# A change to a kernel

A Trainium2 kernel in raw Bass. Each change is traced through the code before it is run; then its result is given, and at the end why.

## The inputs

From the reference program:

~~~python
D_MODEL = 1024
BATCH = 1
SEQ = 256
DEPTH = 2
HEAD_DIM = 64
ROT_DIM = HEAD_DIM // 4
ROPE_THETA = 500000.0
NORM_EPS = 1e-6
Q_BLOCK = 128
D_FF = 2816
NEG_INF = -1e30
A_GROUPS = 4
A_CHUNK = 128
A_WIDTH = A_GROUPS * HEAD_DIM
B_HEADS = 12
B_KV_HEADS = 3
B_WIDTH = B_HEADS * HEAD_DIM
B_KV_WIDTH = B_KV_HEADS * HEAD_DIM
CMP_LEN = 32
CMP_STRIDE = 16
CMP_HIDDEN = 256
SLC_BLOCK = 64
SLC_TOPN = 8
WINDOW = 512
N_BRANCH = 3
FORCE_SCORE = 1e4
C_HEADS = 8
C_WIDTH = C_HEADS * HEAD_DIM
IDX_HEADS = 4
IDX_DIM = 32
IDX_ROT = IDX_DIM // 4
DSA_TOPK = 256
D_HEADS = 8
D_WIDTH = D_HEADS * HEAD_DIM
MOBA_BLOCK = 256
MOBA_TOPK = 3
EVEN_SPLITS = (2 * A_WIDTH, B_WIDTH) + (B_KV_WIDTH,) * 6 + (B_HEADS * N_BRANCH,)
ODD_SPLITS = (C_WIDTH, HEAD_DIM, HEAD_DIM, IDX_HEADS * IDX_DIM, IDX_DIM, IDX_HEADS, D_WIDTH, D_WIDTH, D_WIDTH)
EVEN_IN = sum(EVEN_SPLITS)
ODD_IN = sum(ODD_SPLITS)
MIX_OUT = A_WIDTH + B_WIDTH
N_EVEN = (DEPTH + 1) // 2
N_ODD = DEPTH // 2
DEPTH_2 = 1
def setup_inputs(seed=0):
    out = dict(first_inputs(seed))
    for name, value in second_inputs(seed + 1).items():
        if name != "x":
            out[name + "_2"] = value
    return out
def setup_inputs(seed=0):
    import zlib
    import numpy as np
    out = dict(_drawn_inputs(seed))
    spreads = {}
    factors = {'ev_cmp_pos_k': 4.312,
     'g_mix_2': 3.409,
     'w1_2': 3.445,
     'w2_2': 3.109,
     'a0_2': 3.999,
     'k_k_2': 62.1,
     'k_a_2': 2.902,
     'lnx_g_2': 58.16,
     'lnx_b_2': 40.218,
     'b_rgate_2': 34.49,
     'b_igate_2': 18.587,
     'g_ffn_2': 2.749,
     'b_rg_2': 6.04,
     'b_re_2': 27.786,
     'g_final_2': 28.014,
     'conv_b_2': 7.695,
     'b_ada_f_2': 3.105}
    for name, (base, spread) in spreads.items():
        noise = np.random.default_rng([zlib.crc32(name.encode()), seed]).standard_normal(out[name].shape)
        drawn = base * np.exp(spread * noise) if base else spread * noise
        out[name] = jnp.asarray(drawn.astype(out[name].dtype))
    for name, factor in factors.items():
        out[name] = (out[name] * factor).astype(out[name].dtype)
    return out
~~~

## The kernel

This version passes the check below. Parts that the changes do not touch are left out, as marked.

~~~python
from contextlib import ExitStack
import numpy as np
import concourse.bass as bass
from concourse import mybir
ALU = mybir.AluOpType
ACT = mybir.ActivationFunctionType
F32 = mybir.dt.float32
F32R = mybir.dt.float32r
I32 = mybir.dt.int32
U32 = mybir.dt.uint32
AX = mybir.AxisListType
P = 128
T = 256
D = 1024
NEG = -1e30
RING = 4
SLOT = 2048
SPLIT_TAGS = {a + b for a in ("f1_0", "f2_0", "f1_1", "f2_1", "moe") for b in "gud"} | {"evin", "odin", "win2"}
NAR = 30400
SRING = 5
UNITS = {"ffn": 11, "moe": 32}
def slot_order():
    o = []
    def units(tag, n):
        for u in range(n):
            o.extend([(tag + "g", u), (tag + "u", u), (tag + "d", u)])
    units("f1_0", 11)
    o.extend([("evin", g, a) for g in range(5) for a in range(2)])
    o.extend([("cmpk", 0), ("cmpk", 1), ("cmpv", 0), ("cmpv", 1)])
    o.extend([("evout", g) for g in range(4)])
    units("f2_0", 11)
    units("f1_1", 11)
    o.extend([("odin", g, a) for g in range(5) for a in range(2)])
    o.extend([("odout", g) for g in range(4)])
    units("f2_1", 11)
    o.extend([("ada", g) for g in range(32)])
    o.extend([("win2", g) for g in range(18)])
    o.extend([("pb", g) for g in range(2)] + [("pa", g) for g in range(2)])
    o.extend([("wout2", g) for g in range(4)])
    units("moe", 32)
    return o
COLS = [
# ... lines 43 to 50 left out
CONSTS = [
# ... lines 52 to 54 left out
def offsets(spec):
    at, out = 0, {}
    for n, w in spec:
        out[n] = (at, w)
        at += w
    return out, at
COFF, NCOL = offsets(COLS)
KOFF, NCON = offsets(CONSTS)
def const_array():
    a = np.zeros((P, NCON), np.float32)
    def put(n, v):
        o, w = KOFF[n]
        a[:v.shape[0], o:o + w] = v.reshape(v.shape[0], w)
# ... lines 68 to 93 left out
    def __init__(self, sem=None, val=None):
        self.sem, self.val, self.used = sem, val, False
class Prog:
    ENG = ("pe", "act", "dve", "pool", "sp")
    def __init__(self, nc, ctx):
        self.nc = nc
        self.q = {e: [] for e in self.ENG}
        self.sem = {e: ctx.enter_context(nc.semaphore("s_" + e)) for e in self.ENG}
        self.last = {e: None for e in self.ENG}
    def op(self, e, fn, after=(), chain=None):
        t = Tok(self.sem[e])
        after = [a for a in flat(after) if a is not None]
        if (chain if chain is not None else e in ("act", "dve", "pool")) and self.last[e] is not None:
            after.append(self.last[e])
        for a in after:
            a.used = True
        self.q[e].append((fn, after, t, 1))
        if fn is not None:
            self.last[e] = t
        return t
    def dma(self, e, fn, sem, val, after=()):
        t = Tok(sem, val)
        after = [a for a in flat(after) if a is not None]
        for a in after:
            a.used = True
        self.q[e].append((fn, after, t, 16))
        return t
# ... lines 121 to 143 left out
def flat(x):
    if x is None or isinstance(x, Tok):
        return [x] if x is not None else []
    out = []
    for y in x:
        out += flat(y)
    return out
def build(nc, W, S, K, XI, POS, OUT):
    with ExitStack() as ctx:
        def sb(name, shape, dt=F32):
            return ctx.enter_context(nc.sbuf_tensor(name, shape, dt))
# ... lines 155 to 158 left out
        cols = sb("cols", [P, NCOL])
        cons = sb("cons", [P, NCON])
        XT = sb("XT", [P, 8, T])
        SQ = sb("SQ", [P, 8, T])
        RS = sb("RS", [P, T])
        pos = sb("pos", [P, 2], I32)
        small = sb("small", [P, 512])
        with ExitStack() as c2:
            AR = c2.enter_context(nc.sbuf_tensor("AR", [P, NAR], F32))
        with ExitStack() as c2:
            HH = c2.enter_context(nc.sbuf_tensor("HH", [P, 8, T], F32R))
            HL = c2.enter_context(nc.sbuf_tensor("HL", [P, 8, T], F32R))
            AH = c2.enter_context(nc.sbuf_tensor("AH", [P, 4, T], F32R))
            AL = c2.enter_context(nc.sbuf_tensor("AL", [P, 4, T], F32R))
            AF = c2.enter_context(nc.sbuf_tensor("AF", [P, 4, T], F32))
            WGAP = c2.enter_context(nc.sbuf_tensor("WGAP", [P, NAR - 7168 - SRING * 4096], F32))
            WH = c2.enter_context(nc.sbuf_tensor("WH", [P, SRING, SLOT], F32R))
            WL = c2.enter_context(nc.sbuf_tensor("WL", [P, SRING, SLOT], F32R))
        ps = ctx.enter_context(nc.psum_tensor("ps", [P, 8, 512], F32))
        wsem = [ctx.enter_context(nc.semaphore(f"w{i}")) for i in range(RING)]
        isem = [ctx.enter_context(nc.semaphore(f"i{i}")) for i in range(5)]
        osem = ctx.enter_context(nc.semaphore("o"))
        def C(n, a=None, b=None):
            o, w = COFF[n]
            a, b = (0, w) if a is None else (a, b)
            return cols[:, o + a:o + b]
        def KC(n, a=None, b=None):
            o, w = KOFF[n]
            a, b = (0, w) if a is None else (a, b)
            return cons[:, o + a:o + b]
        ident = KC("ident")
        t_x = g.dma("act", lambda e: e.dma_start(XT[:, :, :], XI), isem[0], 16)
        t_k = g.dma("act", lambda e: e.dma_start(cons[:, :], K), isem[1], 16)
        t_c = g.dma("act", lambda e: e.dma_start(cols[:, :], S), isem[2], 16)
# ... lines 193 to 197 left out
        def load(after=()):
            n = st["load"]
            if n >= len(order):
                return
            st["load"] += 1
            freed[n] = g.dma("sp", lambda e, n=n: e.dma_start(ring[:, n % RING, :], W[n]),
                             wsem[n % RING], 16 * (n // RING + 1), after)
        for _ in range(RING):
            load()
        def take(key):
            n = st["take"]
            assert order[n] == key, (order[n], key)
            st["take"] += 1
            s = Slot()
            s.t, s.n = freed[n], n
            s.ap = ring[:, n % RING, :]
            return s
        read = {}
        def done(s, tok):
            read[s.n] = tok
            while st["load"] < len(order) and st["load"] - RING in read:
                load([read[st["load"] - RING]])
# ... lines 220 to 233 left out
        guard = [None]
        def split_upto():
            while sp_st["n"] < min(len(order_split), sp_st["on"]):
                n = sp_st["n"]
                if rprev[n] is not None and rprev[n] not in sread:
                    return
                i = order_split[n]
                if i != st["take"] or i not in freed:
                    return
                s = take(order[i])
                r = rpos[n]
                prev = sread.get(rprev[n])
                hs = []
                for q in range(4):
                    c = slice(q * 512, q * 512 + 512)
                    a = op("act", lambda e, c=c, r=r, s=s: e.activation(WH[:, r, c], s.ap[:, c], ACT.Copy), [s.t, prev, guard], chain=False)
                    b = op("dve", lambda e, c=c, r=r, s=s: e.tensor_tensor(WL[:, r, c], s.ap[:, c], WH[:, r, c].bitcast(F32), ALU.subtract),
                           [s.t, prev, guard, a], chain=False)
                done(s, b)
                stok[n] = b
                sp_st["n"] += 1
        class Pair:
            def __init__(self, h, l, n=None, t=None):
                self.h, self.l, self.n, self.t = h, l, n, t
            def view(self, f):
                return Pair(f(self.h), f(self.l), self.n, self.t)
        def enable(n_tags):
            sp_st["on"] = max([spos[i] for i in order_split if order[i][0] in n_tags]) + 1
            split_upto()
        def wtake(key):
            n = ssl.setdefault("n", 0)
            ssl["n"] = n + 1
            assert order[order_split[n]] == key, (key, order[order_split[n]])
            split_upto()
            r = rpos[n]
            return Pair(WH[:, r, :], WL[:, r, :], n, stok[n])
        def wdone(p, tok):
            sread[p.n] = tok
            split_upto()
        def mm3(out, A, B, start, stop, after=(), skip=False):
            op("pe", lambda e: e.matmul(out, A.h, B.h, start=start, stop=False, skip_group_check=skip), after)
            op("pe", lambda e: e.matmul(out, A.h, B.l, start=False, stop=False, skip_group_check=skip))
            return op("pe", lambda e: e.matmul(out, A.l, B.h, start=False, stop=stop, skip_group_check=skip))
        def mm(out, lhsT, rhs, start, stop, after=(), skip=False, tr=False):
            if tr:
                return op("pe", lambda e: e.transpose(out, lhsT, rhs), after)
            return op("pe", lambda e: e.matmul(out, lhsT, rhs, start=start, stop=stop, skip_group_check=skip), after)
        def tt(e, out, a, b, o, after=(), chain=None):
            return op(e, lambda q: q.tensor_tensor(out, a, b, o), after, chain)
        def ts(e, out, a, s1, s2, o0, o1=None, after=(), chain=None):
            if o1 is None:
                return op(e, lambda q: q.tensor_scalar(out, a, s1, None, o0), after, chain)
            return op(e, lambda q: q.tensor_scalar(out, a, s1, s2, o0, o1), after, chain)
        def rsq(out, a, after=(), pw=-0.5):
            x = act(out, a, ACT.Sqrt, [after, g.last["dve"]])
            if pw < 0:
                return op("dve", lambda q: q.reciprocal(out, out), [x])
            op("dve", None, [x], chain=False)
            return x
        def stt(out, a, s, b, o0, o1, after=(), chain=None):
            return op("dve", lambda q: q.scalar_tensor_tensor(out=out, in0=a, scalar=s, in1=b, op0=o0, op1=o1), after, chain)
        def act(out, a, f, after=(), chain=None, **kw):
            return op("act", lambda q: q.activation(out, a, f, **kw), after, chain)
        def cp(e, out, a, after=(), chain=None):
            if e == "act":
                return act(out, a, ACT.Copy, after, chain)
            return op(e, lambda q: q.tensor_copy(out, a), after, chain)
        bank = {i: [] for i in range(8)}
        def norm(gain, xtoks, eps, shift=None, gaintok=(), out=SQ, bk=7, outfree=(), split=True):
            tk = []
            for i in range(4):
                tk.append(act(SQ[:, 2 * i:2 * i + 2, :], XT[:, 2 * i:2 * i + 2, :], ACT.Square, [xtoks, t_k]))
            for k in range(8):
                m = mm(ps[:, bk, 0:T], KC("ones"), SQ[:, k, :], k == 0, k == 7, [tk[k // 2], bank[bk] if k == 0 else ()])
            a = ts("dve", RS[:, :], ps[:, bk, 0:T], 1.0 / D, eps, ALU.mult, ALU.add, [m])
            bank[bk] = [a]
            rsq(RS[:, :], RS[:, :], pw=-0.5)
            r = []
            for k in range(0, 8, 2):
                for kk in (k, k + 1):
                    x = stt(out[:, kk, :], XT[:, kk, :], gain[:, kk:kk + 1], RS[:, :], ALU.mult, ALU.mult, [t_c, gaintok, outfree], chain=kk == 0)
                    if shift is not None:
                        x = ts("dve", out[:, kk, :], out[:, kk, :], shift[:, kk:kk + 1], None, ALU.add, after=[gaintok, x], chain=False)
                if split:
                    y = cp("act", HH[:, k:k + 2, :], out[:, k:k + 2, :], [x, guard], chain=False)
                    z = tt("dve", HL[:, k:k + 2, :], out[:, k:k + 2, :], HH[:, k:k + 2, :].bitcast(F32), ALU.subtract, [y, guard], chain=False)
                    r += [(x, z)] * 2
                else:
                    r += [x] * 2
            return r
        HP = [Pair(HH[:, k, :], HL[:, k, :]) for k in range(8)]
        def units(tag, n, ht, scale_unit=None):
            firstw = [list(bank[b]) for b in range(4)]
            nb = 4 if scale_unit is None else 3
            used = {}
            readd = {}
            def down(u, j, wd, tok, last):
                m = None
                for d in range(8):
                    first = u == 0 and j == 0 and d % 2 == 0
                    m = mm3(ps[:, d // 2, (d % 2) * T:(d % 2) * T + T], wd.view(lambda w: w[:, j * 1024 + d * 128:j * 1024 + (d + 1) * 128]),
                            Pair(AH[:, (2 * u + j) % 4, :], AL[:, (2 * u + j) % 4, :]), first, last,
                            [wd.t, tok, firstw[d // 2] if first else ()], skip=True)
                readd[2 * u + j] = m
                if j == 1:
                    wdone(wd, m)
                return m
            pend = None
            wds = {}
            for u in range(n):
                wg, wu = wtake((tag + "g", u)), wtake((tag + "u", u))
                if scale_unit is not None and u == 0:
                    nextcw = scale_unit(0)
                for j in range(2):
                    i = 2 * u + j
                    b = 4 + i % nb
                    for k in range(8):
                        mm3(ps[:, b, 0:T], wg.view(lambda w: w[:, k * 256 + j * 128:k * 256 + j * 128 + 128]), HP[k], k == 0, k == 7,
                            [wg.t, ht[k], bank[b] if k == 0 else ()])
                    for k in range(8):
                        mu = mm3(ps[:, b, T:2 * T], wu.view(lambda w: w[:, k * 256 + j * 128:k * 256 + j * 128 + 128]), HP[k], k == 0, k == 7, [wu.t])
                    if j == 1:
                        wdone(wg, mu)
                        wdone(wu, mu)
                    si = i % 4
                    a = act(AF[:, si, :], ps[:, b, 0:T], ACT.Silu, [mu, used.get(i - 4), guard], chain=False)
                    x = tt("dve", AF[:, si, :], AF[:, si, :], ps[:, b, T:2 * T], ALU.mult, [a, mu], chain=False)
                    bank[b] = [x]
                    if scale_unit is not None:
                        x = tt("dve", AF[:, si, :], AF[:, si, :], nextcw[0], ALU.mult, [x, nextcw[1]], chain=False)
                        bank[7] = [x]
                    y = cp("act", AH[:, si, :], AF[:, si, :], [x, readd.get(i - 4)], chain=False)
                    z = tt("dve", AL[:, si, :], AF[:, si, :], AH[:, si, :].bitcast(F32), ALU.subtract, [y, readd.get(i - 4)], chain=False)
                    used[i] = z
                    if pend is not None:
                        m = down(*pend, False)
                    if scale_unit is not None and j == 1 and u + 1 < n:
                        nextcw = scale_unit(u + 1)
                    if j == 0:
                        wds[u] = wtake((tag + "d", u))
                    pend = (u, j, wds[u], z)
            return down(*pend, True)
        def ffn(tag, gain, xtoks):
            ht = norm(gain, xtoks, 1e-6)
            m = units(tag, 11, ht)
            r = []
            for b in range(4):
                xv = XT[:, 2 * b:2 * b + 2, :].rearrange("p a t -> p (a t)")
                x = stt(xv, ps[:, b, :], 0.5, xv, ALU.mult, ALU.add, [m], chain=False)
                bank[b] = [x]
                r.append(x)
            return r
        def proj_tok(tag, ncol, Z, ht, free=()):
            r = []
            for gi in range(5):
# ... lines 389 to 405 left out
        def proj_out(tag, O, otoks, xin):
            OT = SQ
            tks = {}
            for n in range(4):
                b = n
                for q in range(4):
                    th, k = divmod(4 * n + q, 8)
                    m = mm(ps[:, b, q * 128:(q + 1) * 128], O[:, th, k * 128:(k + 1) * 128], ident, 1, 1,
                           [otoks, bank[b] if q == 0 else ()], tr=True)
                th, k0 = divmod(4 * n, 8)
                x = cp("act" if n % 2 else "dve", OT[:, k0:k0 + 4, th * 128:(th + 1) * 128],
                       ps[:, b, :].rearrange("p (k t) -> p k t", k=4), [m], chain=False)
                bank[b] = [x]
                tks[n] = x
            r = []
            for gi in range(4):
                s = take((tag, gi))
                w = s.ap.rearrange("p (k n) -> p k n", k=8)
                b = 4 + gi
                for j in range(2):
                    for k in range(8):
                        m = mm(ps[:, b, j * T:(j + 1) * T], w[:, k, j * 128:(j + 1) * 128], OT[:, k, :], k == 0, k == 7,
                               [s.t, list(tks.values()), bank[b] if k == 0 and j == 0 else ()])
                done(s, m)
                xv = XT[:, 2 * gi:2 * gi + 2, :].rearrange("p a t -> p (a t)")
                x = tt("dve", xv, ps[:, b, :], xv, ALU.add, [m], chain=False)
                bank[b] = [x]
                r.append(x)
            return r
        posf = small[:, 0:2]
        ang = small[:, 16:32]
        kk_ = small[:, 32:48]
# ... lines 438 to 440 left out
        for th in range(2):
            ts("dve", ang[:, th * 8:(th + 1) * 8], KC("inv"), posf[:, th:th + 1], None, ALU.mult, after=[t_k])
        MAGIC = 12582912.0
# ... lines 444 to 451 left out
        PI = 3.1415925
# ... lines 453 to 475 left out
        def ev():
            evn[0] += 1
            return "act" if evn[0] % 2 else "dve"
        def headT(Z, c0, nh, dst, after, banks, hd=64):
# ... lines 480 to 492 left out
        def attention(items, SB, PT, stats, maskof, finish):
            n = len(items)
            stage = {}
            def s_stage(i):
                br, th, heads, qT, kT, V, deps = items[i]
                nk = 128 * (th + 1)
                b0 = 2 * (i % 2)
                sview = ps[:, b0:b0 + 2, :].rearrange("p b n -> p (b n)")[:, 0:4 * nk]
                for q, h in enumerate(heads):
                    for kb in range(th + 1):
                        m = mm(sview[:, q * nk + kb * 128:q * nk + kb * 128 + 128], qT(h)[:, th, :], kT(h)[:, kb, :], True, True,
                               [deps, bank[b0] if q == 0 else (), bank[b0 + 1] if q == 0 else ()])
                sbv = SB[:, i % 2, 0:4 * nk].rearrange("p (h k) -> p h k", h=4)
                mk, mt = maskof(br, th)
                mk = mk.unsqueeze(1).broadcast_to([P, 4, nk])
                x = stt(sbv, sview.rearrange("p (h k) -> p h k", h=4), 0.125, mk, ALU.mult, ALU.add,
                        [m, mt, stage.get(("pt", i - 2))])
                bank[b0] = bank[b0 + 1] = [x]
                mx = stats[:, i, 0:4]
                op("dve", lambda e: e.tensor_reduce(mx, sbv, AX.X, ALU.max))
                y = ts("dve", mx, mx, -1.0, None, ALU.mult)
                for q in range(4):
                    z = act(sbv[:, q, :], sbv[:, q, :], ACT.Exp, [y], chain=False, bias=stats[:, i, q:q + 1],
                            accum_out=stats[:, i, 4 + q:5 + q])
                w = op("dve", lambda e: e.reciprocal(stats[:, i, 8:12], stats[:, i, 4:8]), [z])
                stage[("e", i)] = z
                stage[("r", i)] = w
            def o_stage(i):
                br, th, heads, qT, kT, V, deps = items[i]
                nk = 128 * (th + 1)
                sbv = SB[:, i % 2, 0:4 * nk].rearrange("p (h k) -> p h k", h=4)
                ob = 6 + i % 2
                blk = [(q, kb) for q in range(4) for kb in range(th + 1)]
                ptk = []
                for c in range(0, len(blk), 4):
                    b = 4 + (c // 4)
                    for w, (q, kb) in enumerate(blk[c:c + 4]):
                        m = mm(ps[:, b, w * 128:(w + 1) * 128], sbv[:, q, kb * 128:(kb + 1) * 128], ident, 1, 1,
                               [stage[("e", i)], bank[b] if w == 0 else ()], tr=True)
                    x = cp("act" if c else "dve", PT[:, i % 2, c * 128:c * 128 + 512], ps[:, b, :], [m, stage.get(("o", i - 2))], chain=False)
                    bank[b] = [x]
                    ptk.append(x)
                stage[("pt", i)] = m
                for q, h in enumerate(heads):
                    for kb in range(th + 1):
                        w = blk.index((q, kb))
                        m = mm(ps[:, ob, q * 64:(q + 1) * 64], PT[:, i % 2, w * 128:(w + 1) * 128], V(h, kb),
                               kb == 0, kb == th, [ptk, bank[ob] if q == 0 and kb == 0 else ()])
                stage[("o", i)] = m
                x = finish(i, items[i], ps[:, ob, 0:256].rearrange("p (h d) -> p h d", h=4), stats[:, i, 8:12], [m, stage[("r", i)]])
                bank[ob] = [x]
                return x
            s_stage(0)
            for i in range(n):
                if i + 1 < n:
                    s_stage(i + 1)
                last = o_stage(i)
            return last
        def carve(*segs):
            segs = [list(x) for x in segs]
            def get(n):
                for sg_ in segs:
                    if sg_[1] - sg_[0] >= n:
                        sg_[0] += n
                        return AR[:, sg_[0] - n:sg_[0]]
                raise AssertionError((n, segs))
            return get
        RB = NAR - SRING * 4096
        enable({"f1_0d", "evin"})
        xt = ffn("f1_0", C("n1_0"), [t_x])
        ht = norm(C("nm_0"), xt, 1e-6)
        get = carve((4096, RB))
        Z = get(2 * 2468).rearrange("p (a n) -> p a n", a=2)
        get = carve((0, 2048), (RB, NAR), (2048, 4096))
        O = get(2 * 1024).rearrange("p (a n) -> p a n", a=2)
        zt = proj_tok("evin", 2468, Z, ht)
        QN = get(3072)[0:64, :].rearrange("p (a h t) -> p a h t", a=2, h=12)
# ... lines 570 to 590 left out
        blk = get(2 * 16 * 45).rearrange("p (w l h n) -> p w l h n", w=2, l=16, h=3)
# ... lines 592 to 618 left out
        KCT = get(48)[0:64, 0:45]
# ... lines 620 to 622 left out
        bank[4] = [tkc]
# ... lines 624 to 628 left out
        VB = get(3 * 256).rearrange("p (g r d) -> p g r d", g=3, r=4)
        op("dve", lambda e: e.memset(VB, 0.0))
        for gi in range(3):
# ... lines 632 to 634 left out
        for gi in range(3):
            for r in range(4):
                tvb = cp("dve", VB[32 * r:32 * r + 32, gi, r, :], ps[32 * r:32 * r + 32, 5, gi * 64:(gi + 1) * 64], [m])
        bank[5] = [tvb]
        tmp = get(2 * 576)
        trq = rope(Z, 512, 18, 64, 8, tmp, [zt_all, tqn])
        QT = get(3072)[0:64, :].rearrange("p (a h t) -> p a h t", a=2, h=12)
        KT = get(2 * 3 * 2 * 128)[0:64, :].rearrange("p (a h t) -> p a h t", a=2, h=6)
        tq = headT(Z, 512, 12, QT, trq, [0, 1])
        tk = headT(Z, 1280, 6, KT, trq, [2, 3])
# ... lines 645 to 701 left out
        SB = SQ[:, :, :].rearrange("p (a b) t -> p a (b t)", a=2)
        PT = get(2048).rearrange("p (a n) -> p a n", a=2)
        stats = small[:, 200:344].rearrange("p (i n) -> p i n", n=12)
        otmp = get(256).rearrange("p (h d) -> p h d", h=4)
        items = []
        for br in range(2):
# ... lines 708 to 714 left out
        def fin_even(i, item, o, r, after):
            br, th, heads = item[0], item[1], item[2]
            tt("dve", r, r, gv[:, th, heads[0]:heads[0] + 4, 1 + br], ALU.mult, after)
            y = tt("dve", otmp, o, r.unsqueeze(2).broadcast_to([P, 4, 64]), ALU.mult)
            z = Ob[:, th, heads[0]:heads[0] + 4, :]
            fin_last[0] = tt("dve", z, z, otmp, ALU.add)
            return y
# ... lines 722 to 725 left out
        xt = proj_out("evout", O, [fin_last[0]], xt)
        enable({"f1_1d", "odin"})
        xt = ffn("f2_0", C("n2_0"), xt)
        xt = ffn("f1_1", C("n1_1"), xt)
        ht = norm(C("nm_1"), xt, 1e-6)
        get = carve((4096, RB))
        Z = get(2 * 2340).rearrange("p (a n) -> p a n", a=2)
        get = carve((0, 2048), (RB, NAR), (2048, 4096))
        O = get(2 * 1024).rearrange("p (a n) -> p a n", a=2)
# ... lines 735 to 739 left out
        IT = get(2 * 5 * 128)[0:32, :].rearrange("p (a h t) -> p a h t", a=2, h=5)
        ti = headT(Z, 2176, 5, IT, r1, [0, 1], hd=32)
        QT = get(2 * 17 * 128)[0:64, :].rearrange("p (a h t) -> p a h t", a=2, h=17)
        tq = headT(Z, 0, 17, QT, r2, [2, 3])
        KT = get(2 * 8 * 128)[0:64, :].rearrange("p (a h t) -> p a h t", a=2, h=8)
        tk = headT(Z, 1088, 8, KT, r2, [4, 5])
        wi = small[:, 104:112].rearrange("p (a h) -> p a h", a=2)
        twi = ts("dve", wi, Z[:, :, 2336:2340], 0.5, None, ALU.mult)
        MS = get(384)
# ... lines 749 to 752 left out
        for th in range(2):
# ... lines 754 to 774 left out
        SB = SQ[:, :, :].rearrange("p (a b) t -> p a (b t)", a=2)
        PT = get(2048).rearrange("p (a n) -> p a n", a=2)
        items = []
        for br in (1, 0):
# ... lines 779 to 788 left out
        def fin_odd(i, item, o, r, after):
            br, th, heads = item[0], item[1], item[2]
            h0 = heads[0] + 8 * br
            fin_last[0] = tt("dve", Oh[:, th, h0:h0 + 4, :], o, r.unsqueeze(2).broadcast_to([P, 4, 64]), ALU.mult, after)
            return fin_last[0]
        attention(items, SB, PT, stats,
                  lambda br, th: (KC("madd%d" % th), t_k) if br else ((MS[:, 0:128] if th == 0 else MS[:, 128:384]), mtok), fin_odd)
        guard[0] = [fin_last[0], g.last["pe"], g.last["act"], g.last["dve"]]
        enable({"f2_1d"})
        xt = proj_out("odout", O, [fin_last[0]], xt)
        xt = ffn("f2_1", C("n2_1"), xt)
        xt = norm(C("nf"), xt, 1e-6, out=XT, split=False)
        MOD = small[:, 344:408]
        cs = small[:, 408:416]
        t0 = act(cs, C("c"), ACT.Silu, [t_c])
        for gi in range(32):
            s = take(("ada", gi))
            w = s.ap.rearrange("p (k n) -> p k n", k=8)
            for j in range(2):
                for k in range(8):
                    m = mm(ps[:, 6, 2 * gi + j:2 * gi + j + 1], w[:, k, j * 128:(j + 1) * 128], cs[:, k:k + 1], k == 0, k == 7,
                           [s.t, t0, bank[6] if gi == 0 and j == 0 and k == 0 else ()])
            done(s, m)
        tmod = tt("dve", MOD, ps[:, 6, 0:64], C("b_ada"), ALU.add, [m])
        bank[6] = [tmod]
        gm = small[:, 416:440]
        for n, (gn, o) in enumerate((("g_mix", 8), ("g_ffn", 32), ("g_final", 56))):
            tgm = stt(gm[:, 8 * n:8 * n + 8], MOD[:, o:o + 8], 1.0, C(gn), ALU.add, ALU.mult)
        ht = norm(gm[:, 0:8], xt, 1e-6, shift=MOD[:, 0:8], gaintok=[tgm, tmod])
        enable({"win2"})
        get = carve((4096, RB + 4096))
        RKV = get(12 * T).rearrange("p (c t) -> p c t", c=12)
        XG = get(8 * T + 12)
        XB = XG[:, 0:4 * (T + 3)].rearrange("p (c t) -> p c t", c=4)
        GB = XG[:, 4 * (T + 3):8 * T + 12].rearrange("p (c t) -> p c t", c=4)
        SG = get(16 * T).rearrange("p (c t) -> p c t", c=16)
        tz = op("pool", lambda e: e.memset(XB[:, :, 0:3], 0.0), [xt])
        pj = []
        for gi in range(18):
# ... lines 828 to 843 left out
                x = act(SG[:, c - 20:c - 18, :], pv, ACT.Sigmoid, [m], chain=False)
            bank[b] = [x]
            pj.append(x)
        get = carve((0, 4096), (RB + 4096 - 692, NAR))
        MG = get(2048).rearrange("p (c t) -> p c t", c=8)
        XX = get(2048).rearrange("p (i t) -> p i t", i=16)
        DX = AR[:, NAR - 2048:NAR].rearrange("p (c t) -> p c t", c=8)
# ... lines 851 to 854 left out
        LW = get(4 * T).rearrange("p (c t) -> p c t", c=4)
        AI = get(4 * T).rearrange("p (c t) -> p c t", c=4)
        GG_ = get(4 * T).rearrange("p (c t) -> p c t", c=4)
# ... lines 858 to 887 left out
        DX = SQ
# ... lines 889 to 905 left out
        XC = get(4 * T).rearrange("p (c t) -> p c t", c=4)
# ... lines 907 to 910 left out
        GR, GI = xm[:, 0:4, :], xm[:, 4:8, :]
# ... lines 912 to 923 left out
        A_, U_ = XB[:, :, 0:T], RKV
        B_ = DX[:, 0:4, :]
# ... lines 926 to 935 left out
        YB = GB
        tyb = tt("dve", YB, XC, GB, ALU.mult)
        def proj_p(tag, Y, ytok, half, acc, b0):
            for gi in range(2):
                s = take((tag, gi))
# ... lines 941 to 961 left out
        for q in range(3):
            X = RKV[:, 4 * q:4 * q + 4, :]
# ... lines 964 to 976 left out
        bank[4] = bank[5] = [x]
# ... lines 978 to 986 left out
        BN = XC
        x = tt("dve", BN, pv, Vr, ALU.mult, [m])
        bank[4] = bank[5] = [x]
        ts("dve", LW, LW, -float(np.exp(-0.5)), None, ALU.mult, after=[outs[0]])
        CU = DX[:, 0:4, :]
# ... lines 992 to 994 left out
        PP = xm[:, 4:8, :]
# ... lines 996 to 1003 left out
        BT = AI
# ... lines 1005 to 1011 left out
        TM = {}
# ... lines 1013 to 1027 left out
        SA = d4.rearrange("p c t -> p (c t)").rearrange("p (j h v) -> p j h v", j=2, h=8)
        UT = Rr.rearrange("p c t -> p (c t)").rearrange("p (q c v) -> p q c v", q=4, c=4)
        GM = get(16 * 512).rearrange("p (i n) -> p i n", i=16)
# ... lines 1031 to 1043 left out
        TN = XG[:, 0:2048].rearrange("p (i t) -> p i t", i=16)
# ... lines 1045 to 1090 left out
        AV = TN[:, 0:8, :].rearrange("p n t -> p (n t)").rearrange("p (i v) -> p i v", i=16)
# ... lines 1092 to 1099 left out
        WT = XX[:, 0:8, :].rearrange("p (c j) t -> p c j t", c=4)
# ... lines 1101 to 1158 left out
        Y = RKV[:, 0:4, :]
# ... lines 1160 to 1162 left out
        Y2 = RKV[:, 4:8, :]
        def headsum(src, after, b0=4):
            for c in range(4):
                m = mm(ps[:, b0 + c // 2, (c % 2) * T:(c % 2) * T + T], KC("bones"), src[:, c, :], True, True, [after, bank[b0 + c // 2] if c % 2 == 0 else ()])
            return m
        m = headsum(Y, [x])
        x = stt(Y, pv, -1.0 / 64, Y, ALU.mult, ALU.add, [m])
        bank[4] = bank[5] = [x]
# ... lines 1171 to 1173 left out
        bank[4] = bank[5] = [x]
# ... lines 1175 to 1184 left out
        for gi in range(4):
# ... lines 1186 to 1198 left out
        xt = r
        ht = norm(gm[:, 8:16], xt, 1e-6, shift=MOD[:, 24:32], gaintok=[tgm], outfree=[m])
        get = carve((7168, RB))
        LG = get(2 * 36).rearrange("p (a n) -> p a n", a=2)
        for th in range(2):
# ... lines 1204 to 1207 left out
        bank[4] = bank[5] = [x]
# ... lines 1209 to 1221 left out
        for gi in range(1, 4):
# ... lines 1223 to 1226 left out
        EW = get(80).rearrange("p (a n) -> p a n", a=2)
        op("dve", lambda e: e.memset(EW, -3e38))
        EL = EW[:, :, 0:32].rearrange("p a (g e) -> p a g e", g=4)
# ... lines 1230 to 1248 left out
        for a in range(2):
            m = mm(ps[0:32, 6, a * 128:(a + 1) * 128], ELf[:, a, :], ident, 1, 1, [x, bank[6] if a == 0 else ()], tr=True)
        CW = get(T)
        tcw = cp("dve", CW[0:32, :], ps[0:32, 6, 0:T], [m])
        bank[6] = [tcw]
        def scale_unit(u):
            o = 0
            m = mm(ps[:, 7, o:o + T], ident[0:32, u:u + 1].broadcast_to([32, 128]), CW[0:32, :], True, True,
                   [tcw, bank[7]])
            return ps[:, 7, o:o + T], m
        m = units("moe", 32, ht, scale_unit)
        r = []
        for c in range(8):
            x = stt(XT[:, c, :], ps[:, c // 2, (c % 2) * T:(c % 2) * T + T], MOD[:, 40 + c:41 + c], XT[:, c, :], ALU.mult, ALU.add, [m], chain=False)
            r.append(x)
            bank[c // 2] = [x]
        ht = norm(gm[:, 16:24], r, 1e-6, shift=MOD[:, 48:56], gaintok=[tgm], outfree=[m], split=False)
        for n in range(4):
            to = g.dma("sp", lambda e, n=n: e.dma_start(OUT[:, 2 * n:2 * n + 2, :], SQ[:, 2 * n:2 * n + 2, :]), osem, 16 * (n + 1), [ht[2 * n + 1]])
        op("sp", lambda e: e.wait_ge(osem, 64) and None, [])
        assert st["take"] == len(order)
        block = ctx.enter_context(nc.Block())
        g.emit(block)
def pack_weights(i):
    def units(tag, wg, wu, wd):
        n = wd.shape[0] // 256 if wd.ndim == 2 else wd.shape[0]
        for u in range(n):
            if wd.ndim == 2:
                gg, uu, dd = wg[:, 256 * u:256 * u + 256], wu[:, 256 * u:256 * u + 256], wd[256 * u:256 * u + 256]
            else:
                gg, uu, dd = wg[u], wu[u], wd[u]
            out[(tag + "g", u)] = kcols(gg)
            out[(tag + "u", u)] = kcols(uu)
            out[(tag + "d", u)] = kcols(dd)
    def kcols(w):
        k = w.shape[0] // 128
        return w.reshape(k, 128, w.shape[1]).transpose(1, 0, 2).reshape(128, -1)
# ... lines 1286 to 1302 left out
        for gi in range(5):
# ... lines 1304 to 1310 left out
        for gi in range(m.shape[1] // 256):
            out[(tag, gi)] = kcols(m[:, 256 * gi:256 * gi + 256])
    for tag, m in (("pa", i["p_a_2"][0]), ("pb", i["p_b_2"][0])):
        for gi in range(2):
# ... lines 1315 to 1317 left out
    W = np.empty((len(order), P, SLOT), np.float32)
# ... lines 1319 to 1323 left out
    def put(n, v):
        o, w = COFF[n]
        a[:v.shape[0], o:o + w] = v.reshape(v.shape[0], w)
    def col(v):
        return v.reshape(-1, P).T
# ... lines 1329 to 1366 left out
def kernel(**inputs):
# ... lines 1368 to 1376 left out
    args = [nc.dram_tensor(n, a.shape, mybir.dt.from_np(a.dtype), kind="ExternalInput").ap() for n, a in arrays.items()]
    out = nc.dram_tensor("out_0", (P, 8, T), F32, kind="ExternalOutput").ap()
# ... lines 1379 to 1383 left out
~~~

## The check

Each version is built for the chip and then run in the instruction-level simulator with its race detector on. The run must end, and the outputs must be finite and agree with the reference within bounds. A version can fail by a data race, a semaphore race, a deadlock, NaN or inf, wrong values, a read of memory that it has not written, or a refusal by the build. The simulator fills memory that was never written with NaN and refuses most reads of bytes that still belong to an earlier tile.

## Change 1, to the kernel above

~~~diff
--- before.py
+++ after.py
@@ -15,15 +15,20 @@
 NEG = -1e30
 RING = 4
 SLOT = 2048
+ADA_IN = ("f2_0", "f1_1", "f2_1")
 SPLIT_TAGS = {a + b for a in ("f1_0", "f2_0", "f1_1", "f2_1", "moe") for b in "gud"} | {"evin", "odin", "win2"}
-NAR = 30400
+NAR = 30000
 SRING = 5
 UNITS = {"ffn": 11, "moe": 32}
 def slot_order():
     o = []
+    ada = [0]
     def units(tag, n):
         for u in range(n):
             o.extend([(tag + "g", u), (tag + "u", u), (tag + "d", u)])
+            if tag in ADA_IN and ada[0] < 32:
+                o.append(("ada", ada[0]))
+                ada[0] += 1
     units("f1_0", 11)
     o.extend([("evin", g, a) for g in range(5) for a in range(2)])
     o.extend([("cmpk", 0), ("cmpk", 1), ("cmpv", 0), ("cmpv", 1)])
@@ -33,7 +38,7 @@
     o.extend([("odin", g, a) for g in range(5) for a in range(2)])
     o.extend([("odout", g) for g in range(4)])
     units("f2_1", 11)
-    o.extend([("ada", g) for g in range(32)])
+    assert ada[0] == 32
     o.extend([("win2", g) for g in range(18)])
     o.extend([("pb", g) for g in range(2)] + [("pa", g) for g in range(2)])
     o.extend([("wout2", g) for g in range(4)])
@@ -298,16 +303,42 @@
             if e == "act":
                 return act(out, a, ACT.Copy, after, chain)
             return op(e, lambda q: q.tensor_copy(out, a), after, chain)
+        MOD = small[:, 344:408]
+        warm = small[:, 488:489]
+        cs = small[:, 408:416]
+        acc = sb("acc", [P, 2, 256])
+        t_cs = act(cs, C("c"), ACT.Silu, [t_c])
+        ada_free = {}
+        def ada_sum(gi):
+            s = take(("ada", gi))
+            w = s.ap.rearrange("p (k n) -> p k n", k=8)
+            a = acc[:, gi % 2, :]
+            x = ts("dve", a, w[:, 0, :], cs[:, 0:1], None, ALU.mult, after=[s.t, t_cs, ada_free.get(gi - 2)], chain=False)
+            for k in range(1, 8):
+                x = stt(a, w[:, k, :], cs[:, k:k + 1], a, ALU.mult, ALU.add, [x], chain=False)
+            done(s, x)
+            return x
+        def ada_out(gi, x):
+            for j in range(2):
+                m = mm(ps[:, 7, j:j + 1], acc[:, gi % 2, j * 128:(j + 1) * 128], KC("ones", 0, 1), True, True, [x, bank[7]])
+            ada_free[gi] = m
+            y = tt("dve", MOD[:, 2 * gi:2 * gi + 2], ps[:, 7, 0:2], C("b_ada", 2 * gi, 2 * gi + 2), ALU.add, [m], chain=False)
+            bank[7] = [y]
+            return y
         bank = {i: [] for i in range(8)}
-        def norm(gain, xtoks, eps, shift=None, gaintok=(), out=SQ, bk=7, outfree=(), split=True):
+        sqread = [None]
+        def norm(gain, xtoks, eps, shift=None, gaintok=(), out=SQ, bk=7, outfree=(), split=True, nextf=ACT.Silu):
             tk = []
             for i in range(4):
-                tk.append(act(SQ[:, 2 * i:2 * i + 2, :], XT[:, 2 * i:2 * i + 2, :], ACT.Square, [xtoks, t_k]))
+                xd = xtoks[len(xtoks) // 4 * (i + 1) - 1] if len(xtoks) >= 4 else xtoks
+                tk.append(act(SQ[:, 2 * i:2 * i + 2, :], XT[:, 2 * i:2 * i + 2, :], ACT.Square, [xd, t_k, sqread], chain=i == 0))
+            act(warm, KC("ones", 0, 1), ACT.Sqrt, chain=False)
             for k in range(8):
                 m = mm(ps[:, bk, 0:T], KC("ones"), SQ[:, k, :], k == 0, k == 7, [tk[k // 2], bank[bk] if k == 0 else ()])
             a = ts("dve", RS[:, :], ps[:, bk, 0:T], 1.0 / D, eps, ALU.mult, ALU.add, [m])
             bank[bk] = [a]
             rsq(RS[:, :], RS[:, :], pw=-0.5)
+            act(warm, KC("ones", 0, 1), nextf, chain=False)
             r = []
             for k in range(0, 8, 2):
                 for kk in (k, k + 1):
@@ -322,22 +353,25 @@
                     r += [x] * 2
             return r
         HP = [Pair(HH[:, k, :], HL[:, k, :]) for k in range(8)]
+        adan, ada_x, t_mod = [0], [None], [None]
         def units(tag, n, ht, scale_unit=None):
             firstw = [list(bank[b]) for b in range(4)]
-            nb = 4 if scale_unit is None else 3
+            nb = 3 if scale_unit is None else 2
             used = {}
             readd = {}
             def down(u, j, wd, tok, last):
-                m = None
+                per = {}
                 for d in range(8):
                     first = u == 0 and j == 0 and d % 2 == 0
                     m = mm3(ps[:, d // 2, (d % 2) * T:(d % 2) * T + T], wd.view(lambda w: w[:, j * 1024 + d * 128:j * 1024 + (d + 1) * 128]),
                             Pair(AH[:, (2 * u + j) % 4, :], AL[:, (2 * u + j) % 4, :]), first, last,
                             [wd.t, tok, firstw[d // 2] if first else ()], skip=True)
+                    if d % 2:
+                        per[d // 2] = m
                 readd[2 * u + j] = m
                 if j == 1:
                     wdone(wd, m)
-                return m
+                return per
             pend = None
             wds = {}
             for u in range(n):
@@ -361,7 +395,7 @@
                     bank[b] = [x]
                     if scale_unit is not None:
                         x = tt("dve", AF[:, si, :], AF[:, si, :], nextcw[0], ALU.mult, [x, nextcw[1]], chain=False)
-                        bank[7] = [x]
+                        bank[6 + u % 2] = [x]
                     y = cp("act", AH[:, si, :], AF[:, si, :], [x, readd.get(i - 4)], chain=False)
                     z = tt("dve", AL[:, si, :], AF[:, si, :], AH[:, si, :].bitcast(F32), ALU.subtract, [y, readd.get(i - 4)], chain=False)
                     used[i] = z
@@ -371,7 +405,17 @@
                         nextcw = scale_unit(u + 1)
                     if j == 0:
                         wds[u] = wtake((tag + "d", u))
+                        if ada_x[0] is not None:
+                            t_mod[0] = ada_out(*ada_x[0])
+                            ada_x[0] = None
+                    elif tag in ADA_IN and adan[0] < 32:
+                        ada_x[0] = (adan[0], ada_sum(adan[0]))
+                        adan[0] += 1
+                        split_upto()
                     pend = (u, j, wds[u], z)
+            if ada_x[0] is not None:
+                t_mod[0] = ada_out(*ada_x[0])
+                ada_x[0] = None
             return down(*pend, True)
         def ffn(tag, gain, xtoks):
             ht = norm(gain, xtoks, 1e-6)
@@ -379,7 +423,7 @@
             r = []
             for b in range(4):
                 xv = XT[:, 2 * b:2 * b + 2, :].rearrange("p a t -> p (a t)")
-                x = stt(xv, ps[:, b, :], 0.5, xv, ALU.mult, ALU.add, [m], chain=False)
+                x = stt(xv, ps[:, b, :], 0.5, xv, ALU.mult, ALU.add, [m[b]], chain=False)
                 bank[b] = [x]
                 r.append(x)
             return r
@@ -427,6 +471,7 @@
                         m = mm(ps[:, b, j * T:(j + 1) * T], w[:, k, j * 128:(j + 1) * 128], OT[:, k, :], k == 0, k == 7,
                                [s.t, list(tks.values()), bank[b] if k == 0 and j == 0 else ()])
                 done(s, m)
+                sqread[0] = m
                 xv = XT[:, 2 * gi:2 * gi + 2, :].rearrange("p a t -> p (a t)")
                 x = tt("dve", xv, ps[:, b, :], xv, ALU.add, [m], chain=False)
                 bank[b] = [x]
@@ -499,9 +544,8 @@
                 b0 = 2 * (i % 2)
                 sview = ps[:, b0:b0 + 2, :].rearrange("p b n -> p (b n)")[:, 0:4 * nk]
                 for q, h in enumerate(heads):
-                    for kb in range(th + 1):
-                        m = mm(sview[:, q * nk + kb * 128:q * nk + kb * 128 + 128], qT(h)[:, th, :], kT(h)[:, kb, :], True, True,
-                               [deps, bank[b0] if q == 0 else (), bank[b0 + 1] if q == 0 else ()])
+                    m = mm(sview[:, q * nk:(q + 1) * nk], qT(h)[:, th, :], kT(h)[:, 0:th + 1, :], True, True,
+                           [deps, bank[b0] if q == 0 else (), bank[b0 + 1] if q == 0 else ()])
                 sbv = SB[:, i % 2, 0:4 * nk].rearrange("p (h k) -> p h k", h=4)
                 mk, mt = maskof(br, th)
                 mk = mk.unsqueeze(1).broadcast_to([P, 4, nk])
@@ -511,17 +555,15 @@
                 mx = stats[:, i, 0:4]
                 op("dve", lambda e: e.tensor_reduce(mx, sbv, AX.X, ALU.max))
                 y = ts("dve", mx, mx, -1.0, None, ALU.mult)
+                yield
                 for q in range(4):
                     z = act(sbv[:, q, :], sbv[:, q, :], ACT.Exp, [y], chain=False, bias=stats[:, i, q:q + 1],
                             accum_out=stats[:, i, 4 + q:5 + q])
-                w = op("dve", lambda e: e.reciprocal(stats[:, i, 8:12], stats[:, i, 4:8]), [z])
                 stage[("e", i)] = z
-                stage[("r", i)] = w
-            def o_stage(i):
+            def t_stage(i):
                 br, th, heads, qT, kT, V, deps = items[i]
                 nk = 128 * (th + 1)
                 sbv = SB[:, i % 2, 0:4 * nk].rearrange("p (h k) -> p h k", h=4)
-                ob = 6 + i % 2
                 blk = [(q, kb) for q in range(4) for kb in range(th + 1)]
                 ptk = []
                 for c in range(0, len(blk), 4):
@@ -529,24 +571,34 @@
                     for w, (q, kb) in enumerate(blk[c:c + 4]):
                         m = mm(ps[:, b, w * 128:(w + 1) * 128], sbv[:, q, kb * 128:(kb + 1) * 128], ident, 1, 1,
                                [stage[("e", i)], bank[b] if w == 0 else ()], tr=True)
-                    x = cp("act" if c else "dve", PT[:, i % 2, c * 128:c * 128 + 512], ps[:, b, :], [m, stage.get(("o", i - 2))], chain=False)
+                    x = cp("dve" if c else "act", PT[:, i % 2, c * 128:c * 128 + 512], ps[:, b, :], [m, stage.get(("o", i - 2))], chain=False)
                     bank[b] = [x]
                     ptk.append(x)
                 stage[("pt", i)] = m
+                stage[("pe", i)] = ptk
+            def o_stage(i):
+                br, th, heads, qT, kT, V, deps = items[i]
+                ob = 6 + i % 2
+                ptk = stage[("pe", i)]
+                blk = [(q, kb) for q in range(4) for kb in range(th + 1)]
                 for q, h in enumerate(heads):
                     for kb in range(th + 1):
                         w = blk.index((q, kb))
                         m = mm(ps[:, ob, q * 64:(q + 1) * 64], PT[:, i % 2, w * 128:(w + 1) * 128], V(h, kb),
                                kb == 0, kb == th, [ptk, bank[ob] if q == 0 and kb == 0 else ()])
                 stage[("o", i)] = m
-                x = finish(i, items[i], ps[:, ob, 0:256].rearrange("p (h d) -> p h d", h=4), stats[:, i, 8:12], [m, stage[("r", i)]])
+                w = op("dve", lambda e: e.reciprocal(stats[:, i, 8:12], stats[:, i, 4:8]), [stage[("e", i)]])
+                x = finish(i, items[i], ps[:, ob, 0:256].rearrange("p (h d) -> p h d", h=4), stats[:, i, 8:12], [m, w])
                 bank[ob] = [x]
                 return x
-            s_stage(0)
-            for i in range(n):
-                if i + 1 < n:
-                    s_stage(i + 1)
-                last = o_stage(i)
+            for i in range(-1, n + 1):
+                sg_ = s_stage(i + 1) if i + 1 < n else iter(())
+                next(sg_, None)
+                if 0 <= i < n:
+                    t_stage(i)
+                next(sg_, None)
+                if i >= 1:
+                    last = o_stage(i - 1)
             return last
         def carve(*segs):
             segs = [list(x) for x in segs]
@@ -798,23 +850,10 @@
         xt = proj_out("odout", O, [fin_last[0]], xt)
         xt = ffn("f2_1", C("n2_1"), xt)
         xt = norm(C("nf"), xt, 1e-6, out=XT, split=False)
-        MOD = small[:, 344:408]
-        cs = small[:, 408:416]
-        t0 = act(cs, C("c"), ACT.Silu, [t_c])
-        for gi in range(32):
-            s = take(("ada", gi))
-            w = s.ap.rearrange("p (k n) -> p k n", k=8)
-            for j in range(2):
-                for k in range(8):
-                    m = mm(ps[:, 6, 2 * gi + j:2 * gi + j + 1], w[:, k, j * 128:(j + 1) * 128], cs[:, k:k + 1], k == 0, k == 7,
-                           [s.t, t0, bank[6] if gi == 0 and j == 0 and k == 0 else ()])
-            done(s, m)
-        tmod = tt("dve", MOD, ps[:, 6, 0:64], C("b_ada"), ALU.add, [m])
-        bank[6] = [tmod]
         gm = small[:, 416:440]
         for n, (gn, o) in enumerate((("g_mix", 8), ("g_ffn", 32), ("g_final", 56))):
-            tgm = stt(gm[:, 8 * n:8 * n + 8], MOD[:, o:o + 8], 1.0, C(gn), ALU.add, ALU.mult)
-        ht = norm(gm[:, 0:8], xt, 1e-6, shift=MOD[:, 0:8], gaintok=[tgm, tmod])
+            tgm = stt(gm[:, 8 * n:8 * n + 8], MOD[:, o:o + 8], 1.0, C(gn), ALU.add, ALU.mult, [t_mod[0]])
+        ht = norm(gm[:, 0:8], xt, 1e-6, shift=MOD[:, 0:8], gaintok=[tgm, t_mod[0]])
         enable({"win2"})
         get = carve((4096, RB + 4096))
         RKV = get(12 * T).rearrange("p (c t) -> p c t", c=12)
@@ -1252,17 +1291,17 @@
         tcw = cp("dve", CW[0:32, :], ps[0:32, 6, 0:T], [m])
         bank[6] = [tcw]
         def scale_unit(u):
-            o = 0
-            m = mm(ps[:, 7, o:o + T], ident[0:32, u:u + 1].broadcast_to([32, 128]), CW[0:32, :], True, True,
-                   [tcw, bank[7]])
-            return ps[:, 7, o:o + T], m
+            b = 6 + u % 2
+            m = mm(ps[:, b, 0:T], ident[0:32, u:u + 1].broadcast_to([32, 128]), CW[0:32, :], True, True,
+                   [tcw, bank[b]])
+            return ps[:, b, 0:T], m
         m = units("moe", 32, ht, scale_unit)
         r = []
         for c in range(8):
-            x = stt(XT[:, c, :], ps[:, c // 2, (c % 2) * T:(c % 2) * T + T], MOD[:, 40 + c:41 + c], XT[:, c, :], ALU.mult, ALU.add, [m], chain=False)
+            x = stt(XT[:, c, :], ps[:, c // 2, (c % 2) * T:(c % 2) * T + T], MOD[:, 40 + c:41 + c], XT[:, c, :], ALU.mult, ALU.add, [m[c // 2]], chain=False)
             r.append(x)
             bank[c // 2] = [x]
-        ht = norm(gm[:, 16:24], r, 1e-6, shift=MOD[:, 48:56], gaintok=[tgm], outfree=[m], split=False)
+        ht = norm(gm[:, 16:24], r, 1e-6, shift=MOD[:, 48:56], gaintok=[tgm], split=False)
         for n in range(4):
             to = g.dma("sp", lambda e, n=n: e.dma_start(OUT[:, 2 * n:2 * n + 2, :], SQ[:, 2 * n:2 * n + 2, :]), osem, 16 * (n + 1), [ht[2 * n + 1]])
         op("sp", lambda e: e.wait_ge(osem, 64) and None, [])
~~~

### Trace

1. The hunks, in order.
   - Constants and `slot_order`: `NAR` goes from 30400 to 30000, and 32 `ada` slots are interleaved into f2_0, f1_1 and f2_1.
   - `MOD`, `cs`, `warm` and new SBUF `acc` [P,2,256]; `ada_sum` runs on DVE, `ada_out` on PE and bank 7.
   - `norm`: a per-pair wait `xd`, `sqread`, and two dummy activations into `warm`.
   - `units`: the gate/up banks become 3 (2 for moe), `down` returns a dict per bank, and the ada hooks are added.
   - `ffn` and the moe residual wait on `m[b]`; `proj_out` sets `sqread`.
   - `attention`: one score matmul per head, and a three-stage generator pipeline.
   - The old ada block is removed; `scale_unit` alternates banks 6 and 7.

2. Slot order. Do the takes match? Each unit is ordered g, u, d, ada. In code, d is taken at j=0 and `take(("ada", gi))` follows at j=1. `split_upto` stops at `if i != st["take"]`, so g of the next unit cannot be taken early. 11+11+10 = 32, and in f2_1 unit 10 both the order and `adan[0] < 32` skip. For the split ring, d of unit u sits 5 behind g of unit u-1, which `wdone` has already released. The orders agree, and no stall appears.

3. The ada arithmetic. `ts` then seven `stt` accumulate w[:,k,:]·cs[k] into `acc`, and a matmul against a ones column sums over partitions. `ada_free.get(gi - 2)` protects `acc` from its previous PE read. Bank 7 is outside banks 4 to 6 and is handed on by `bank[7] = [y]`. The second `start=True` matmul clears bits, not data (the Trainium skill's PSUM page), so column 0 survives. The formula is right if `acc` owns its bytes.

4. Where does `acc` live? `AR` is allocated in `with ExitStack() as c2:` and released when that block ends. HH, HL, AH, AL, AF, WGAP, WH and WL are then allocated in a second such block. Their total is 2048+2048+3·1024+(NAR-7168-20480)+20480 = NAR floats: this is a deliberate alias of the same range, and it too is released. `acc = sb("acc", [P, 2, 256])` is called after both releases. A release that lets HH reuse AR's start also lets `acc` have it. The bytes at AR's start are HH: `acc[:, 0, :]` covers HH[:,0,:] and `acc[:, 1, :]` covers HH[:,1,:], 256 floats each.

5. Effect, f2_0 by hand. `norm` writes HH[:,0..7,:]. Unit 0 runs its gate/up matmuls with HP[0..7]. At j=1 `ada_sum(0)` writes `acc[:, 0, :]`, which is HH[:,0,:]. Unit 1 multiplies `HP[0]` by wg and wu: the high half is now adaLN partial sums. At unit 1 j=1, `ada_sum(1)` destroys HH[:,1,:]. From unit 2 on, both chunks are wrong, through unit 10, and the same occurs in f1_1 and f2_1.

6. Is that collision a data race or an ordered overwrite? Write after read: the DVE multiply `[a, mu]` waits for the last gate/up matmul, and the `ts` of `ada_sum` follows it in the strict FIFO DVE queue, so it starts after those reads. Read after write: unit 1's g slot can be split only after ada is taken, so its DVE token `wg.t` is behind the ada instructions, and the k matmuls wait on it. Next trip: the same. Both directions are ordered, so the effect is finite wrong data rather than a race. `acc` itself is read by `ada_out` before HH is rewritten by the next `norm`.

7. `NAR` and the carves. RB = 30000-20480 = 9520. Even Z needs 4936 of 5424 floats, and odd Z needs 4680; both fit. In the second network `carve((4096, RB + 4096))` gives RKV 4096..7168, XG 7168..9228, SG 9228..13324, under 13616. The next carve is `carve((0, 4096), (RB + 4096 - 692, NAR))`. In the old version 13324 was 9920+4096-692, exactly the end of SG. Now it begins at 12924, 400 floats inside SG. MG and XX fill 0..4096, so the next `get` from the second segment (LW, unless a left-out line takes some first) lies over SG chunk 14 from column 112 and all of chunk 15. The segment is still 17076 long, so no assertion catches this. The Sigmoid values are presumably used in `proj_p`, whose body is left out, so the consumer is not visible; the overlap itself is certain.

8. `norm` waits. Does `xd` cover each pair? Lists of four give r[i], which wrote XT pair i; lists of eight give r[2i+1]. The RS reciprocal depends on all eight matmuls, so later XT reads are covered. SQ as `OT` is guarded by `sqread`, the last `proj_out` matmul. The wout2 body is left out and is not judged. `warm` at column 488 is outside the printed uses of `small`.

9. Attention. At i=-1 the first item runs both halves. `("pt", i-2)` is set before the score write of item i, and `("o", i-2)` before `t_stage(i)`. The reciprocal waits on the last Exp. At th=1 the joined score matmul has 256 moving columns per head and stays in one bank, since two heads fill a 512-column bank.

10. moe: banks 4 and 5 for gate/up, banks 6 and 7 for scales. `scale_unit(u+1)` waits on `bank[b]`, last set by unit u-1's multiply. `m[c // 2]` is the last matmul in that bank, so the residual read is ordered.

11. Weighing. The first fault met is `acc` on HH chunks 0 and 1 during f2_0; the Trainium skill does not say how the allocator places a late tensor, but HH's alias of AR shows that released space is reused. The second is the stale 692, which moves scratch onto SG. Both give finite, ordered corruption of large parts of the activations. No deadlock or refusal follows from the printed lines. The forecast is wrong values, with a data race as the less likely alternative.

Verdict before the run: it gives wrong values (chance of passing: 4 in 100).

### Result

The version read memory that it had not written, or went out of bounds.

~~~text
RuntimeError: Attempt to read data for sbuf tensor HH (id: 15) accessed memory that's potentially conflicting with
  - acc (line 159, 
~~~

## Trying a fix

Step 4 found it: HH (id 15) is read where `acc` now owns bytes; line 159, where the message is cut, is the return in `sb`. WGAP idles during the units, so it can hold `acc`. Then `NAR` needs no cut, and restoring it cures step 7's stale 692.

~~~diff
--- before.py
+++ after.py
@@ -18,5 +18,5 @@
 ADA_IN = ("f2_0", "f1_1", "f2_1")
 SPLIT_TAGS = {a + b for a in ("f1_0", "f2_0", "f1_1", "f2_1", "moe") for b in "gud"} | {"evin", "odin", "win2"}
-NAR = 30000
+NAR = 30400
 SRING = 5
 UNITS = {"ffn": 11, "moe": 32}
@@ -307,5 +307,5 @@
         warm = small[:, 488:489]
         cs = small[:, 408:416]
-        acc = sb("acc", [P, 2, 256])
+        acc = WGAP[:, 0:512].rearrange("p (a n) -> p a n", a=2)
         t_cs = act(cs, C("c"), ACT.Silu, [t_c])
         ada_free = {}
~~~

WGAP has 30400-7168-20480 = 2752 floats and `acc` takes 512, off HH, AH and WH. SBUF use equals that of the passing kernel, and SG again ends at 13324, where the next carve starts. Z and XG share those bytes at other times; the unit matmuls and the following norms order the two uses. A left-out line that keeps data in WGAP across a unit loop, or a later fault in the left-out wout2 body, remains the risk. Chance of passing: 80 in 100.

The patched version passed the check.

The pass confirms that `acc` inside `WGAP` removes the refused read; the patched version was not run on a chip. `WGAP` does not idle in the moe units, as the try had it: `CW`, carved from `(7168, RB)`, lies in it there and `scale_unit` reads it. This does no harm, because the ada hooks run only for the tags in `ADA_IN`. The patch cures the fault, keeps the ada work inside the units, and gives up only the cut of `NAR`. Neither hunk was tested alone, so the effect of the 692 mismatch is not proven. That bound stays tied to `NAR`; writing it from the end of `SG` would remove the tie.

## Why change 1 failed

The deciding rule is the check's: the simulator refuses most reads of bytes that still belong to an earlier tile. Before the change, the printed lines place no SBUF tensor after the two closed `c2` blocks. A chip would be harmed too (not run): by the code's order, later units multiply adaLN partial sums in place of normalised activations.

The trace in hindsight. Steps 4 and 5 found the overlap. Step 6 rightly ruled out a race, but it weighed only a race against finite wrong data. Step 11 went wrong: it forecast wrong values and wrote "No deadlock or refusal follows from the printed lines", as if the run would reach the comparison. The stated check refuses most reads of bytes that still belong to an earlier tile, and unit 1's read of `HP[0]` after `ada_sum(0)` is likely such a read; that rule and the placement of `acc` pointed to a refusal beforehand.

The ordering that step 6 showed is right: the `ts` follows, in the DVE queue, the multiply that waits on `mu`. An order between the accesses does not satisfy the ownership check.

Step 7's second fault is real arithmetic: 9520+4096-692 = 12924, while `SG` ends at 13324. In the patched version `NAR` is 30400 again, so the bound is 9920+4096-692 = 13324. No run shows the effect of the overlap, since the failing run stopped at `HH`.

To carry over. When a change adds a tensor after scoped allocations whose handles stay in use, check whether it lands on their released bytes and whether either handle reads bytes last written through the other. If so, and the accesses are ordered, expect the simulator's ownership check, which refuses most such reads, to stop the run before any value comparison.
